# A change to a kernel

A Trainium2 kernel in raw Bass. Each change is traced through the code before it is run; then its result is given, and at the end why.

## The inputs

From the reference program:

~~~python
D_MODEL = 1024
BATCH = 1
SEQ = 1024
DEPTH = 1
DA_HEADS = 4
DA_HEAD_DIM = 64
DA_V_DIM = 2 * DA_HEAD_DIM
DA_QK_WIDTH = DA_HEADS * 2 * DA_HEAD_DIM
DA_WIDTH = DA_HEADS * DA_V_DIM
Q_BLOCK = 128
HB_HEADS = 4
HB_HEAD_DIM = 64
HB_WIDTH = HB_HEADS * HB_HEAD_DIM
MAX_NEG_LOGIT = 80.0
GC_HEADS = 4
GC_KEY_DIM = 32
GC_VAL_DIM = 64
GC_KEY_WIDTH = GC_HEADS * GC_KEY_DIM
GC_WIDTH = GC_HEADS * GC_VAL_DIM
GC_GATE_RANK = 16
GC_GATE_NORMALIZER = 16.0
CHUNK = 64
N_BRANCH = 3
D_FF = 4 * D_MODEL
N_MOD = 6
EPS = 1e-6
IN_SIZES = (DA_QK_WIDTH, DA_QK_WIDTH, DA_WIDTH,
            HB_WIDTH, HB_WIDTH, HB_WIDTH, HB_WIDTH, HB_WIDTH,
            GC_KEY_WIDTH, GC_KEY_WIDTH, GC_WIDTH, GC_WIDTH,
            GC_GATE_RANK, GC_GATE_RANK,
            N_BRANCH * D_MODEL)
D_IN = (2 * DA_QK_WIDTH + DA_WIDTH + 5 * HB_WIDTH + 2 * GC_KEY_WIDTH + 2 * GC_WIDTH
        + 2 * GC_GATE_RANK + N_BRANCH * D_MODEL)
DEPTH_2 = 2
HEAD_DIM = 64
ROPE_THETA = 500000.0
GRID_W = 64
def setup_inputs(seed=0):
    out = dict(first_inputs(seed))
    for name, value in second_inputs(seed + 1).items():
        if name != "x":
            out[name + "_2"] = value
    return out
def setup_inputs(seed=0):
    import zlib
    import numpy as np
    out = dict(_drawn_inputs(seed))
    spreads = {}
    factors = {'diff_subln_g': 4.325,
     'hgrn_norm_g': 4.165,
     'gla_gate_b': 4.848,
     'gla_norm_g': 4.706,
     'norm_mix_2': 2.85,
     'even_gmlp_norm_2': 4.384,
     'even_b_spatial_2': 4.292,
     'odd_cq_norm_2': 8.0,
     'odd_ckv_norm_2': 8.0,
     'odd_dq_norm_2': 8.0,
     'odd_dk_norm_2': 8.0,
     'final_norm_2': 2.837}
    for name, (base, spread) in spreads.items():
        noise = np.random.default_rng([zlib.crc32(name.encode()), seed]).standard_normal(out[name].shape)
        drawn = base * np.exp(spread * noise) if base else spread * noise
        out[name] = __import__('jax').numpy.asarray(drawn.astype(out[name].dtype))
    for name, factor in factors.items():
        out[name] = (out[name] * factor).astype(out[name].dtype)
    return out
~~~

## The kernel

This version passes the check below. Parts that the changes do not touch are left out, as marked.

~~~python
import concourse.bass as bass
from concourse import mybir
from concourse.alu_op_type import AluOpType as ALU
from contextlib import ExitStack
import numpy as np
F32 = mybir.dt.float32
F32R = mybir.dt.float32r
U32 = mybir.dt.uint32
U8 = mybir.dt.uint8
ACT = mybir.ActivationFunctionType
AX = mybir.AxisListType
P = 128
S = 1024
# ... lines 14 to 16 left out
HALF = 512
# ... lines 18 to 23 left out
class Stage:
# ... lines 25 to 32 left out
    def sb(self, name, shape, dt=F32):
        return self.ctx.enter_context(self.nc.sbuf_tensor(f"{self.name}_{name}", shape, dt))
    def ps(self, name, shape):
        return self.ctx.enter_context(self.nc.psum_tensor(f"{self.name}_{name}", shape, F32))
    def sem(self, name):
        self.sems.append(self.nc.alloc_semaphore(f"{self.name}_{name}"))
        return self.sems[-1]
# ... lines 40 to 43 left out
        self.eng, self.sem, self.n, self.base = eng, sem, 0, 0
# ... lines 45 to 93 left out
def twin_buffer(nc, ctx, name, shape):
    with nc.sbuf_tensor(f"{name}_r", shape, F32R) as reduced:
        pass
    return ctx.enter_context(nc.sbuf_tensor(name, shape, F32)), reduced
# ... lines 98 to 221 left out
def norm_stage(nc, m, name, src, gain, out=None):
    with Stage(nc, name) as st:
# ... lines 224 to 226 left out
        TP = st.ps("tp", [P, 2, KD, P])
# ... lines 228 to 306 left out
    def __init__(self, st, units, maps, scale, bias=None):
# ... lines 308 to 440 left out
def gemm_stage(nc, m):
    with Stage(nc, "even_gemm") as st:
# ... lines 443 to 452 left out
        A, TP = st.ps("acc", [P, 4, HALF]), st.ps("tp", [P, 2, HALF])
# ... lines 454 to 460 left out
        params = [(cos, m["cos_even"]), (sin, m["sin_even"])]
# ... lines 462 to 464 left out
        def _(sp):
# ... lines 466 to 468 left out
            for t_, src in params:
# ... lines 470 to 492 left out
        def _(pe):
            pe.wait_ge(m["ident_in"], 16)
            for n in range(N + 1):
                if n < N:
# ... lines 497 to 503 left out
                    for k in range(KD):
                        if n == 0 and k % 4 == 0:
                            pe.wait_ge(first_split, k // 4 + 1)
                        ins = three_passes(pe, A[:, n % 4, 0:WIDE], [h[:, k, toks] for h in (h_high, h_low)],
# ... lines 508 to 521 left out
        def _(act):
# ... lines 523 to 525 left out
            for n in range(N + 1):
                if n < N:
# ... lines 528 to 531 left out
                    act.activation(x[:, n % 3, 0:WIDE], A[:, n % 4, 0:WIDE], ACT.Copy).then_inc(x_in, 1)
# ... lines 533 to 540 left out
        def _(dve):
# ... lines 542 to 551 left out
            dve.wait_ge(par_in, 16 * len(params))
# ... lines 553 to 562 left out
def odd_gemm_stage(nc, m):
    with Stage(nc, "odd_gemm") as st:
# ... lines 565 to 586 left out
        A, TP, CT = st.ps("acc", [P, 4, HALF]), st.ps("tp", [P, 2, HALF]), st.ps("ct", [P, 2, HALF])
# ... lines 588 to 600 left out
        params = list(zip(trig, (m["cos_row"], m["sin_row"], m["cos_col"], m["sin_col"])))
        params += [(gq, m["odd_dq_norm_2"]), (gk, m["odd_dk_norm_2"]), (gcq, m["odd_cq_norm_2"]),
# ... lines 603 to 611 left out
        def _(sp):
            for s_ in range(2):
# ... lines 614 to 618 left out
                if s_ == 0:
                    for t_, src in params:
# ... lines 621 to 643 left out
        def _(pe):
            pe.wait_ge(m["ident_in"], 16)
            def tile(g, s_, t):
# ... lines 647 to 653 left out
                for k in range(KD):
                    ins = three_passes(pe, A[:, g % 4, 0:widths[s_]], [h[:, k, toks] for h in (h_high, h_low)],
# ... lines 656 to 688 left out
        def _(act):
# ... lines 690 to 708 left out
            for t in range(NT):
                act.wait_ge(low_done, t + 1)
                act.activation(low[:, t, :], A[:, t % 4, 0:LOW], ACT.Copy)
                if t:
                    act.wait_ge(low_sq, t)
                act.activation(junk[:, 0:QR], A[:, t % 4, 0:QR], ACT.Square, accum_out=ssl[:, 0, t:t + 1])
                act.activation(junk[:, QR:QR + KR], A[:, t % 4, QR:QR + KR], ACT.Square, accum_out=ssl[:, 1, t:t + 1])\
# ... lines 716 to 721 left out
            for n in range(N + 1):
                if n < N:
# ... lines 724 to 727 left out
                    act.activation(x[:, n % 3, :], A[:, (NT + n) % 4, 0:WIDE], ACT.Copy).then_inc(x_in, 1)
                    if n:
                        act.wait_ge(root_in, n)
                    act.activation(sq6, A[:, (NT + n) % 4, 0:NB * P], ACT.Square).then_inc(sq_in, 1)
# ... lines 732 to 748 left out
        def _(dve):
# ... lines 750 to 764 left out
            dve.wait_ge(par_in, 16 * len(params))
            for a in range(2):
                for tables, angle in ((turned_cos, trig[2 * a]), (turned_sin, trig[2 * a + 1])):
                    for table, g in zip(tables, (gq, gk)):
                        cols = slice(32 * a, 32 * a + 32)
                        dve.tensor_tensor(table[:, :, cols].rearrange("p t (b c) -> p t b c", b=2),
                                          angle[:, :].rearrange("p (t c) -> p t c", c=16).unsqueeze(2)
                                          .to_broadcast([P, NT, 2, 16]),
                                          g[:, cols].rearrange("p (b c) -> p b c", b=2).unsqueeze(1)
# ... lines 774 to 826 left out
def mla_gemm_stage(nc, m, slot):
    with Stage(nc, "mla_gemm") as st:
        G, W, RO = 4, 96, 32
# ... lines 830 to 838 left out
        A, TP = st.ps("acc", [P, 4, HALF]), st.ps("tp", [P, 2, 2 * G, P])
# ... lines 840 to 866 left out
        def _(pe):
            for n in range(N + 1):
                if n < N:
# ... lines 870 to 873 left out
                    for k in range(2):
                        three_passes(pe, A[:, b, 0:KN], [c[:, k, toks] for c in (c_high, c_low)],
                                     [v[:, g, k * KN:(k + 1) * KN] for v in (w_high, w_low)], k == 0, k == 1)
                    three_passes(pe, A[:, b + 1, :], [c[:, 2, toks] for c in (c_high, c_low)],
# ... lines 878 to 890 left out
        def _(act):
            for n in range(N + 1):
                if n < N:
# ... lines 894 to 898 left out
                    act.activation(x[:, n % 3, 0:KN], A[:, b, 0:KN], ACT.Copy)
                    act.activation(x[:, n % 3, KN:], A[:, b + 1, :], ACT.Copy).then_inc(x_in, 1)
# ... lines 901 to 920 left out
def heads_stage(nc, m, kind):
    with Stage(nc, kind) as st:
# ... lines 923 to 940 left out
        TP = st.ps("turned", [P, 2, 4, P])
# ... lines 942 to 948 left out
        LOADS = 6 if mla else 2
# ... lines 950 to 986 left out
        def _(pe):
            for n in range(-1, N + 1):
                if n + 1 < N:
# ... lines 990 to 1001 left out
                    for half in range(2):
                        cols = slice(half * HALF, (half + 1) * HALF)
                        for j, (q_, k_) in enumerate(passes):
                            for hd in range(2):
                                r = slice(64 * hd, 64 * hd + 64)
                                ins = pe.matmul(SA[:, 2 * hd + half, :], q_[r, :], k_[r, cols], start=j == 0,
# ... lines 1008 to 1136 left out
def even_stage(nc, m):
    with Stage(nc, "even") as st:
# ... lines 1139 to 1153 left out
        SA, TP = st.ps("scores", [P, 4, HALF]), st.ps("turned", [P, 2, 4, P])
# ... lines 1155 to 1473 left out
def diff_gemm_stage(nc, m):
    with Stage(nc, "diff_gemm") as st:
# ... lines 1476 to 1484 left out
        A = st.ps("acc", [P, 4, HALF])
# ... lines 1486 to 1521 left out
        def _(pe):
            for n in range(N):
# ... lines 1524 to 1529 left out
                for k in range(KD):
# ... lines 1531 to 1539 left out
                    ins = three_passes(pe, A[:, n % 4, :], left, right, k == 0, k == KD - 1)
                ins.then_inc(done, 1)
        @block.scalar
        def _(act):
# ... lines 1544 to 1551 left out
            for n in range(N):
# ... lines 1553 to 1555 left out
                act.activation(x[:, n % KEEP, :], A[:, n % 4, :], ACT.Copy).then_inc(x_in, 1)
# ... lines 1557 to 1571 left out
def diff_stage(nc, m):
    with Stage(nc, "diff") as st:
# ... lines 1574 to 1587 left out
        TP = st.ps("turned", [P, 2, 4, P])
# ... lines 1589 to 1618 left out
        def _(pe):
            for n in range(-1, N + 2):
                if n + 1 < N:
# ... lines 1622 to 1630 left out
                    for half in range(2):
                        cols = slice(half * HALF, (half + 1) * HALF)
                        for j, (q_, k_) in enumerate(passes):
                            for mp in range(2):
                                r = slice(64 * mp, 64 * mp + 64)
                                ins = pe.matmul(SA[:, 2 * mp + half, :], q_[r, :], k_[r, cols], start=j == 0, stop=j == 2)
# ... lines 1637 to 1769 left out
def out_norm_stage(nc, m, name, src, gain, gate=None, scale=None, shift=None, turned=range(KD), keep=None, layer=None, ahead=None, o_turned_in=None,
                   halves=False):
    with Stage(nc, name) as st:
# ... lines 1773 to 1783 left out
        TP, Y, TH = st.ps("tp", [P, 2, KD, P]), st.ps("y_ps", [P, 2, HALF]), st.ps("th", [P, KD, P])
# ... lines 1785 to 1901 left out
        def _(dve):
# ... lines 1903 to 1912 left out
            def add(t, half):
                n, cols = 2 * t + half, slice(half * HALF, (half + 1) * HALF)
# ... lines 1915 to 1923 left out
                if gate is not None:
                    dve.tensor_tensor(h[:, t % 2, cols], Y[:, half, :], gt[:, cols], ALU.mult).then_inc(y_free, 1)
                    dve.wait_ge(y_free, n + 1)
                    dve.tensor_tensor(x[:, t % KEEP, cols], x[:, t % KEEP, cols], h[:, t % 2, cols], ALU.add)\
                       .then_inc(added, 1)
                else:
                    dve.tensor_tensor(x[:, t % KEEP, cols], x[:, t % KEEP, cols], Y[:, half, :], ALU.add).then_inc(y_free, 1)
# ... lines 1931 to 1977 left out
def mlp_stage(nc, m):
    with Stage(nc, "mlp") as st:
        TURNS, F = 8, 4
# ... lines 1981 to 1994 left out
        w2 = [t.rearrange("p (k n) -> p k n", k=F) for t in (w_high[:, 1, :], buf_r[:, 1, :])]
# ... lines 1996 to 2025 left out
        def _(pe):
            def hidden(i):
                pe.wait_ge(w_split, i * 2 + 1)
                for n in range(NZ):
# ... lines 2030 to 2032 left out
                    for k in range(KD):
                        if n == 0 and k % 2 == 0:
                            pe.wait_ge(first_split, k // 2 + 1)
                        cols, toks = slice(f * P, (f + 1) * P), slice(th * HALF, (th + 1) * HALF)
                        ins = three_passes(pe, Z[:, n % 4, :], [w[:, k, cols] for w in w1],
# ... lines 2038 to 2040 left out
            def output(i, n, half, t):
                if n >= 4:
                    pe.wait_ge(y_free, i * NY + (n - 3))
                for k in range(F):
# ... lines 2045 to 2048 left out
                    toks, cols = slice(t * P, (t + 1) * P), slice(half * HALF, (half + 1) * HALF)
                    ins = three_passes(pe, Y[:, n % 4, :], [u[:, k, toks] for u in (u_high, u_low)],
                                       [w[:, k, cols] for w in w2], k == 0, k == F - 1)
# ... lines 2052 to 2114 left out
        def _(dve):
# ... lines 2116 to 2135 left out
            def add(i, n, half, t):
                cols = slice(half * HALF, (half + 1) * HALF)
                dve.wait_ge(y_done, i * NY + (n + 1))
                dve.tensor_tensor(y[:, n % 2, :], Y[:, n % 4, :], gt[:, cols], ALU.mult).then_inc(y_free, 1)
                dve.wait_ge(y_free, i * NY + (n + 1))
                dve.tensor_tensor(x[:, t, cols], x[:, t, cols], y[:, n % 2, :], ALU.add).then_inc(added, 1)
# ... lines 2142 to 2255 left out
            dve.tensor_scalar(ss[:, :, :], ss[:, :, :], 1.0 / C, EPS, ALU.mult, ALU.add).then_inc(root_in, 1)
            dve.wait_ge(root, 1)
            step(dve.reciprocal(ss[:, :, :], ss[:, :, :]))
            step(dve.tensor_tensor(v, v, ss[:, :, :].unsqueeze(3).to_broadcast([P, NT, G, C]), ALU.mult))
            dve.tensor_tensor(z[:, :, W2:2 * W2], z[:, :, W2:2 * W2],
                              gn[:, :].unsqueeze(1).to_broadcast([P, NT, W2]), ALU.mult).then_inc(v_ready, 1)
            for g in range(G):
                dve.wait_ge(mixed, g + 1)
                u = z[:, :, g * C:(g + 1) * C]
                dve.scalar_tensor_tensor(m["oN"][:, :, 768 + g * C:768 + (g + 1) * C],
                                         M[:, g % 2, :].rearrange("p (t c) -> p t c", c=C), bs[:, g:g + 1], u,
                                         ALU.add, ALU.mult).then_inc(gated, 1)
def scans_stage(nc, m):
    MAX_NEG_LOGIT = 80.0
    with Stage(nc, "scans") as st:
        NC, LEVELS, KEEP = S // P, 8, 3
        HEADS, DK, VW = (4, 2, 2), (32, 64, 64), (256, 128, 128)
        OFF, GOFF = (768, 512, 640), (0, 256, 384)
        LEV0, NTU = (0, 32, 48, 64), 6
        first = m["ring"].take(2)
        buf, buf_r, ready = m["ring"].buf, m["ring"].buf_r, m["ring"].ready
        h_high = buf_r[:, 2:4, :].rearrange("p a n -> p (a n)").rearrange("p (k s) -> p k s", k=KD)
        h_low = m["hT_r"]
        T = st.sb("T", [P, 2, 3, S])
        V0 = st.sb("V0", [P, NT, 256])
        V12, V12_r = twin_buffer(nc, st.ctx, "scans_V12", [P, NT, 256])
        V = (V0[:, :, :], V12[:, :, 0:P], V12[:, :, P:2 * P])
        stg = st.sb("stg", [P, KEEP, HALF])
        c, c_r = twin_buffer(nc, st.ctx, "scans_c", [P, 2, S])
        E = st.sb("E", [P, 2, S])
        KQ, KQ_r = twin_buffer(nc, st.ctx, "scans_KQ", [P, 2, S])
        AT = m["oN"][:, :, 0:4 * P]
        dec = st.sb("dec", [P, 2, NC])
        ss = st.sb("ss", [P, NT, 4])
        masks = st.sb("masks", [P, LEVELS, P], U8)
        restart = st.sb("restart", [P, S], U8)
        own = (st.sb("own32", [P, 256]), st.sb("own64", [P, P]))
# ... lines 2293 to 2299 stand in the diff
            return ps.rearrange("p a n -> p (a n)").rearrange("p (c v) -> p c v", v=256)
        (par_in, t_done, t_in, n_done, n_in, gate_mm, mags, logs, neg_k, keys, spans, spans_e, kend, kt_turned, kn_in,
         kv_done, kv_used, qe_exp, inter_ready, inter_done, inter_used, x_ready, x_exp, kq_ready, lev_done, sel_done,
         intra_done, out_done, root_in, root, stepped, acted, lb_in, q_ready, g_in, g_ready, bg_done,
         bg_out, h_cast, h_split, rank_in, pair_in, first_cast, first_split, w_cast, w_split) = (
            st.sem(x) for x in (
                "par_in", "t_done", "t_in", "n_done", "n_in", "gate_mm", "mags", "logs", "neg_k", "keys", "spans",
                "spans_e", "kend", "kt_turned", "kn_in", "kv_done", "kv_used", "qe_exp", "inter_ready", "inter_done",
                "inter_used", "x_ready", "x_exp", "kq_ready", "lev_done", "sel_done", "intra_done", "out_done",
                "root_in", "root", "stepped", "acted", "lb_in", "q_ready", "g_in", "g_ready", "bg_done",
                "bg_out", "h_cast", "h_split", "rank_in", "pair_in", "first_cast", "first_split", "w_cast", "w_split"))
        w_in = [st.sem(f"w_in{b}") for b in range(2)]
        stored = [st.sem(f"stored{b}") for b in range(KEEP)]
# ... lines 2313 to 2319 stand in the diff
                 for n in range(NT if what == "N" else 2 * len(cols))]
        STAGED = [("gla", 0, 0, t) for t in range(NT)] + [tile for tile in TILES if tile[0] != "T"]
        def split_after(b):
            at, found = 0, []
            for j, (what, x, cols) in enumerate(LOADS):
                count = NT if what == "N" else 2 * len(cols)
                if j == 0 and b == count - 1:
                    found += [1, 2]
                if j >= 2 and b == at + count // 2 - 1 and j + 1 < len(LOADS):
                    found.append(j + 1)
                at += count
            return found
        def halves_of(high, low, n):
            return [v.rearrange("p (k n) -> p k n", n=n) for v in (high, low)]
        def region(j):
            r, size = (j - 1) % 2, KD * P * len(LOADS[j][2])
            return buf_r[:, r, SLOT // 2:SLOT // 2 + size], buf_r[:, r, 0:size], buf[:, r, 0:size]
        flat_c, flat_k = c_r[:, :, :].rearrange("p a n -> p (a n)"), KQ_r[:, :, :].rearrange("p a n -> p (a n)")
        rank_raw = V12[:, 0, :]
        FIRST = ((flat_k, flat_c, c[:, :, :].rearrange("p a n -> p (a n)"), 256),
                 (V12_r[:, 1, :], V12_r[:, 0, :], rank_raw, 32),
                 (m["oN_r"][:, 4:8, :].rearrange("p t n -> p (t n)"), m["oN_r"][:, 0:4, :].rearrange("p t n -> p (t n)"),
                  m["oN"][:, 0:4, :].rearrange("p t n -> p (t n)"), HALF),
                 (buf_r[:, 1, :], buf_r[:, 0, :], buf[:, 0, :], HALF))
        PRO, KV = (24.0, 42.0, 42.0), (7.0, 6.0, 6.0)
        MID, LEV = (1.7, 0.0, 0.0), (4.5, 8.0, 8.0)
        COST = {"T": 0.681 * KD, "N": 0.681 * KD, "gate": 0.681 * KD}
        ends, total = [], 0.0
        for tile in TILES:
            total += COST[tile[0]]
            ends.append(total)
        def upto(us):
            return sum(1 for e in ends if e <= us + 1e-6)
        def turn_start(u):
            return sum(PRO[:u]) + sum(KV[:u]) + sum(LEVELS * (MID[x] + LEV[x]) for x in range(u))
        def point(u, what, lv=0):
            us = turn_start(u)
            if what == "pro":
                return us + PRO[u]
            if what == "kv":
                return us + PRO[u] + KV[u]
            return us + PRO[u] + KV[u] + (lv + 1) * (MID[u] + LEV[u])
        def last_of(what, u):
            return max(b for b, tile in enumerate(TILES) if tile[0] == what and (what == "N" or tile[1] == u)) + 1
        def last_tile(j):
            return max(b for b, tile in enumerate(TILES) if tile[2] == j) + 1
        def chunks(ap):
            return ap.rearrange("p (c n) -> p c n", n=P)
        @block.sync
        def _(sp):
            def slots(row, k, n):
                return m["w_all"][row, :, 0:k * n].rearrange("p (k n) -> p k n", k=k)
            sp.dma_start(FIRST[0][2].rearrange("p (k n) -> p k n", n=256), slots(12, KD, 288)[:, :, 0:256])\
              .then_inc(ready[first % RING], 16)
# ... lines 2374 to 2379 stand in the diff
                for of in range(2):
                    sp.dma_start(FIRST[3][2].rearrange("p (k n) -> p k n", n=HALF)[:, :, (2 * of + x) * P:(2 * of + x + 1) * P],
                                 m["w_hgrn"][x, :, :].rearrange("p (k n) -> p k n", k=KD)[:, :, (3 + of) * P:(4 + of) * P])\
                      .then_inc(pair_in, 16)
            def load(j):
                what, x, cols = LOADS[j]
                n = P * len(cols)
                to = region(j)[2].rearrange("p (k n) -> p k n", n=n)
                sp.wait_ge(bg_done, last_tile(max(j - 2, 0)))
                if what == "gate":
                    branch, q = divmod(x, 4)
                    src = slots(14 + branch + 4 * (q // 2), KD, HALF)[:, :, (q % 2) * n:(q % 2 + 1) * n]
                else:
                    src = m["w_hgrn"][x - 1, :, :].rearrange("p (k n) -> p k n", k=KD)[:, :, cols[0] * P:cols[0] * P + n]
                sp.dma_start(to, src).then_inc(w_in[(j - 1) % 2], 16)
            def load_values():
                sp.wait_ge(bg_done, last_tile(len(LOADS) - 2))
                for h in range(4):
                    sp.dma_start(buf[:, 0, :].rearrange("p (k n) -> p k n", k=KD)[:, :, h * P:(h + 1) * P],
                                 m["w_diff"][h, :, :].rearrange("p (k n) -> p k n", k=KD)[:, :, 2 * P:3 * P])\
                      .then_inc(m["v_in"], 16)
            staged = 0
            def store(width, dst):
                sp.dma_start(dst, stg[:, staged % KEEP, 0:width]).then_inc(stored[staged % KEEP], 16)
            for t in range(NT):
                sp.wait_ge(n_in, t + 1)
                store(256, m["gs"][t * P:(t + 1) * P, 0:256])
                staged += 1
            for b, (what, x, j, n) in enumerate(TILES):
                for later in range(1, len(LOADS)):
                    if last_tile(max(later - 2, 0)) == b + 1:
                        load(later)
                if last_tile(len(LOADS) - 2) == b + 1:
                    load_values()
                if what == "T":
                    continue
                sp.wait_ge(bg_out, b + 1)
                if what == "N":
                    store(256, m["gs"][n * P:(n + 1) * P, 256:512])
                else:
                    store(HALF, m["gates"][2 * x + n // 2, :, (n % 2) * HALF:(n % 2 + 1) * HALF])
                staged += 1
            for b in range(KEEP):
                sp.wait_ge(stored[b], 16 * len(range(b, len(STAGED), KEEP)))
        @block.gpsimd
        def _(pool):
            for b in range(len(TILES)):
                for later in split_after(b):
                    high, low, raw = region(later)
                    pool.wait_ge(w_cast, later)
                    pool.tensor_tensor(low, raw, high.bitcast(F32), ALU.subtract).then_inc(w_split, 1)
        @block.tensor
        def _(pe):
            at = [0, 0, 0.0]
            def background(us):
                while at[0] < len(TILES) and at[2] < us - 1e-6:
                    b, k = at[0], at[1]
                    what, x, j, n = TILES[b]
                    width = P * len(LOADS[j][2]) if j else HALF
                    w = halves_of(FIRST[3][0], FIRST[3][1], HALF) if what == "N" else halves_of(*region(j)[0:2], width)
                    if k == 0:
                        if n == 0:
                            if what == "N":
                                pe.wait_ge(first_split, 4)
                            else:
                                pe.wait_ge(w_split, j)
                        if b >= 2:
                            pe.wait_ge(bg_out, b - 1)
                    if what == "N":
                        left, right = [h[:, k, n * P:(n + 1) * P] for h in (h_high, h_low)], [v[:, k, :] for v in w]
                    else:
                        o, toks = (n // 2) * P, slice((n % 2) * HALF, (n % 2 + 1) * HALF)
                        left, right = [v[:, k, o:o + P] for v in w], [h[:, k, toks] for h in (h_high, h_low)]
                    ins = three_passes(pe, G[:, b % 2, :], left, right, k == 0, k == KD - 1)
                    at[2] += COST[what] / KD
                    at[1] = (k + 1) % KD
# ... lines 2456 to 2463 stand in the diff
                if n == 0 or n == 4:
                    pe.wait_ge(first_split, which + 1)
                if n < 2:
                    pe.wait_ge(h_split, 2 * n + 2)
                if n >= 4:
                    pe.wait_ge(t_in, n - 3)
                for k in range(KD):
                    ins = three_passes(pe, A[0:width, n % 4, :], [v[:, k, o:o + width] for v in w],
                                       [h[:, k, (n % 2) * HALF:(n % 2 + 1) * HALF] for h in (h_high, h_low)],
                                       k == 0, k == KD - 1)
                ins.then_inc(t_done, 1)
            wn = halves_of(FIRST[2][0], FIRST[2][1], HALF)
            pe.wait_ge(first_split, 3)
# ... lines 2477 to 2486 stand in the diff
                for k in range(KD):
                    ins = three_passes(pe, B[:, t % 2, :], [h[:, k, t * P:(t + 1) * P] for h in (h_high, h_low)],
                                       [v[:, k, :] for v in wn], k == 0, k == KD - 1)
                ins.then_inc(n_done, 1)
            for u in range(3):
                gla, H = u == 0, HEADS[u]
                Tu, Vu = T[:, u % 2, :, :], V[u]
                background(point(u, "pro"))
                if not gla:
                    background(ends[last_of("N", u) - 1])
                for d in range(2):
                    pe.wait_ge(kend, 2 * u + d + 1)
                    for t in range(NC):
                        ins = pe.transpose(A[:, 2 * d + t // 4, (t % 4) * P:(t % 4 + 1) * P],
                                           E[:, d, t * P:(t + 1) * P], m["ident"][:])
                    ins.then_inc(kt_turned, 1)
                if gla:
                    pe.wait_ge(n_in, NT)
                else:
                    pe.wait_ge(bg_out, last_of("N", u))
                for d in range(2):
                    pe.wait_ge(kn_in, 2 * u + d + 1)
                    if d:
                        pe.wait_ge(kv_used, 2 * u + 1)
                    for t in range(NC):
                        to = B8[:, t, :] if not gla else quarter(B[:, :, :] if t < 4 else A[:, 2 * d:2 * d + 2, :])[:, t % 4, :]
                        ins = pe.matmul(to, KQ[:, d, t * P:(t + 1) * P], Vu[:, t, :], start=True, stop=True)
                    ins.then_inc(kv_done, 1)
                background(point(u, "kv"))
                pe.wait_ge(inter_ready, u + 1)
                for t in range(NC):
                    to = B8[:, t, :] if not gla else quarter(B[:, :, :] if t < 4 else A[:, 0:2, :])[:, t % 4, :]
                    o = 256 if gla else P
                    pe.matmul(to, E[:, 0, t * P:(t + 1) * P], AT[:, t, 0:o], start=True, stop=False)
                    ins = pe.matmul(to, E[:, 1, t * P:(t + 1) * P], AT[:, t, o:2 * o], start=False, stop=True)
                ins.then_inc(inter_done, 1)
                if gla:
                    pe.wait_ge(inter_used, 1)
                for lv in range(LEVELS):
                    pe.wait_ge(kq_ready, u * LEVELS + lv + 1)
                    right = Tu[:, 0, :] if lv == 0 else KQ[:, 1, :]
                    for pair in range(H // 2):
# ... lines 2529 to 2531 left out
                        for t in range(NC):
                            cc = slice(t * P, (t + 1) * P)
                            for h in range(2):
                                r = slice(DK[u] * (2 * pair + h), DK[u] * (2 * pair + h + 1))
                                ins = pe.matmul(A[:, 2 * h + t // 4, (t % 4) * P:(t % 4 + 1) * P],
                                                KQ[r, 0, cc], right[r, cc], start=True, stop=True)
# ... lines 2538 to 2541 left out
                for t in range(NC):
                    for h in range(H):
                        to = B8[:, t, 64 * h:64 * h + 64] if not gla else \
                            quarter(B[:, :, :] if t < 4 else A[:, 0:2, :])[:, t % 4, 64 * h:64 * h + 64]
# ... lines 2546 to 2551 left out
        def _(act):
            step = Steps(act, acted)
            taken = [0]
            def drain(to):
                while taken[0] < min(to, len(TILES)):
                    b = taken[0]
                    what, x, j, n = TILES[b]
                    act.wait_ge(bg_done, b + 1)
                    if what == "T":
                        if x == 2 and n == 0:
                            act.wait_ge(out_done, 1)
                        act.activation(T[:, x % 2, LOADS[j][2][n // 2], (n % 2) * HALF:(n % 2 + 1) * HALF], G[:, b % 2, :],
                                       ACT.Copy).then_inc(bg_out, 1)
                    else:
                        s_ = STAGED.index((what, x, j, n))
                        if what == "N":
                            act.activation(V12[:, n, :], G[:, b % 2, 0:256], ACT.Copy)
                        act.wait_ge(stored[s_ % KEEP], 16 * (s_ // KEEP))
                        width, src = (HALF, G[:, b % 2, :]) if what == "gate" else (256, G[:, b % 2, 256:512])
                        act.activation(stg[:, s_ % KEEP, 0:width], src, ACT.Copy).then_inc(bg_out, 1)
                    for later in split_after(b):
                        high, low, raw = region(later)
                        act.wait_ge(w_in[(later - 1) % 2], 16 * ((later - 1) // 2 + 1))
                        act.wait_ge(bg_done, last_tile(max(later - 2, 0)))
                        act.activation(high, raw, ACT.Copy).then_inc(w_cast, 1)
                    taken[0] += 1
            def cast_h(q):
                toks = slice(q * 2 * P, (q + 1) * 2 * P)
                act.activation(h_high[:, :, toks], m["hT"][:, :, toks], ACT.Copy).then_inc(h_cast, 1)
            def cast_first(which, sem, count):
                high, low, raw, n = FIRST[which]
                act.wait_ge(sem, count)
                act.activation(high, raw, ACT.Copy).then_inc(first_cast, 1)
            cast_h(0)
            cast_h(1)
            cast_first(0, ready[first % RING], 16 * (first // RING + 1))
            cast_h(2)
            cast_h(3)
            cast_first(1, rank_in, 16)
# ... lines 2591 to 2597 stand in the diff
                j, hh = n // 2, slice((n % 2) * HALF, (n % 2 + 1) * HALF)
# ... lines 2599 to 2605 stand in the diff
                act.activation(V[0][:, t, :], B[:, t % 2, 0:256], ACT.Copy)
                if t >= KEEP:
                    act.wait_ge(stored[t % KEEP], 16 * (t // KEEP))
                act.activation(stg[:, t % KEEP, 0:256], B[:, t % 2, 256:512], ACT.Copy).then_inc(n_in, 1)
            m["ring"].release(act)
            for u in range(3):
                gla = u == 0
                Tu, q0 = T[:, u % 2, :, :], upto(turn_start(u))
                q1 = upto(point(u, "pro"))
                if not gla:
                    q1 = max(q1, last_of("N", u))
                def part(x):
                    return q0 + (q1 - q0) * x // 6
                if not gla:
                    drain(last_of("T", u))
                    act.wait_ge(bg_out, last_of("T", u))
                    act.activation(Tu[:, 0, :], Tu[:, 0, :], ACT.Silu).then_inc(q_ready, 1)
                    drain(part(1))
                    act.wait_ge(root_in, u)
                    act.activation(ss[:, :, 0:HEADS[u - 1]], ss[:, :, 0:HEADS[u - 1]], ACT.Sqrt).then_inc(root, 1)
                    drain(part(2))
                act.wait_ge(mags, u + 1)
                step(act.activation(E[:, :, :], E[:, :, :], ACT.Exp, scale=-1.0))
                if not gla:
                    step(act.activation(KQ[:, :, :], KQ[:, :, :], ACT.Exp))
                    for d in range(2):
                        o = 2 * (u - 1) + d
                        last = act.activation(KQ[:, d, :], KQ[:, d, :], ACT.Ln, bias=1.0, scale=lb[:, o:o + 1])
                    step(last)
                act.activation(E[:, :, :], E[:, :, :], ACT.Ln, bias=1.0).then_inc(logs, 1)
                drain(part(3 if gla else 4))
                if not gla:
                    act.wait_ge(neg_k, u)
                    act.activation(Tu[:, 1:3, :], Tu[:, 1:3, :], ACT.Exp, scale=-1.0).then_inc(keys, 1)
                act.wait_ge(spans, u + 1)
                step(act.activation(E[:, :, :], E[:, :, :], ACT.Exp))
                act.activation(dec[:, :, :], dec[:, :, :], ACT.Exp).then_inc(spans_e, 1)
                drain(q1)
                for d in range(2):
                    act.wait_ge(kt_turned, 2 * u + d + 1)
                    act.activation(KQ[:, d, :], A[:, 2 * d:2 * d + 2, :].rearrange("p a n -> p (a n)"), ACT.Copy)\
                       .then_inc(kn_in, 1)
                step(act.activation(E[:, :, :], c[:, :, :], ACT.Exp))
                act.nop().then_inc(qe_exp, 1)
                drain(upto(point(u, "kv")))
                for lv in range(1, LEVELS):
                    for d in range(2):
                        act.wait_ge(x_ready, 2 * (u * (LEVELS - 1) + lv - 1) + d + 1)
                        act.activation(E[:, d, :], E[:, d, :], ACT.Exp).then_inc(x_exp, 1)
                    drain(upto(point(u, "lv", lv - 1)))
                for b in range(KEEP):
                    done = [s_ for s_, tile in enumerate(STAGED) if s_ % KEEP == b
                            and tile[0] == ("gla" if gla else "N")]
                    act.wait_ge(stored[b], 16 * (max(done) // KEEP + 1))
                cg = c[:, :, :].rearrange("p a n -> p (a n)")[:, 0:NT * VW[u]]
                act.dma_start(cg.rearrange("p (t v) -> p t v", v=VW[u]),
                              m["gs"][:, GOFF[u]:GOFF[u] + VW[u]].rearrange("(t p) v -> p t v", p=P)).then_inc(g_in, 16)
                act.wait_ge(g_in, 16 * (u + 1))
                act.activation(cg, cg, ACT.Silu).then_inc(g_ready, 1)
                drain(upto(point(u, "lv", LEVELS - 1)))
            act.wait_ge(root_in, 3)
            act.activation(ss[:, :, 0:2], ss[:, :, 0:2], ACT.Sqrt).then_inc(root, 1)
            drain(len(TILES))
# ... lines 2669 to 2674 stand in the diff
                dve.tensor_tensor(h_low[:, :, toks], m["hT"][:, :, toks], h_high[:, :, toks].bitcast(F32), ALU.subtract)\
                   .then_inc(h_split, 1)
            def low_first(which):
                high, low, raw, n = FIRST[which]
                dve.wait_ge(first_cast, which + 1)
                dve.tensor_tensor(low, raw, high.bitcast(F32), ALU.subtract).then_inc(first_split, 1)
            low_h(0)
            low_h(1)
            low_first(0)
            low_h(2)
            low_h(3)
            low_first(1)
            low_first(2)
            dve.wait_ge(par_in, 16 * len(params))
            step(dve.tensor_copy(masks[:].rearrange("p l n -> p (l n)"), E[:, 0, :]))
            step(dve.tensor_copy(restart[:], E[:, 1, :]))
            dve.tensor_tensor(lbx[:], lbx[:], lbx[:], ALU.subtract).then_inc(lb_in, 1)
            dve.wait_ge(lb_in, 2)
            step(dve.reciprocal(om[:], lb[:]))
            step(dve.tensor_tensor(lb[:], lb[:], om[:], ALU.mult))
            step(dve.tensor_tensor(lb[:], lb[:], lb[:], ALU.subtract))
            step(dve.tensor_scalar(om[:], lb[:], -1.0, 1.0, ALU.mult, ALU.add))
            low_first(3)
            for u in range(3):
                gla, H, W = u == 0, HEADS[u], VW[u]
                Tu, Vu = T[:, u % 2, :, :], V[u]
                if not gla:
                    dve.wait_ge(bg_out, last_of("T", u))
                    z = Tu[:, 1:3, :]
                    dve.tensor_scalar(KQ[:, :, :], z, -1.0, MAX_NEG_LOGIT, ALU.mult, ALU.min)
                    kf, kb = Tu[:, 1, :], Tu[:, 2, :]
                else:
                    for n in range(4):
                        dve.wait_ge(gate_mm, n + 1)
                        step(dve.tensor_scalar(c[:, n // 2, (n % 2) * HALF:(n % 2 + 1) * HALF], A[:, n, :],
                                               b2[:, n // 2:n // 2 + 1], None, ALU.add))
                    z = c[:, :, :]
                    kf = kb = Tu[:, 1, :]
                dve.scalar_tensor_tensor(E[:, :, :], z, -1.0, z, ALU.mult, ALU.max).then_inc(mags, 1)
                dve.wait_ge(mags, u + 1)
                if not gla:
                    dve.wait_ge(q_ready, u)
                else:
                    dve.wait_ge(t_in, 8)
                step(dve.tensor_scalar(Tu[:, 0, :], Tu[:, 0, :], DK[u] ** -0.5, None, ALU.mult))
                dve.wait_ge(logs, u + 1)
                if not gla:
                    step(dve.scalar_tensor_tensor(KQ[:, :, :], z, 0.0, KQ[:, :, :], ALU.min, ALU.add))
                    step(dve.tensor_tensor(KQ[:, :, :], KQ[:, :, :], E[:, :, :], ALU.subtract))
                    dve.scalar_tensor_tensor(z, z, 0.0, E[:, :, :], ALU.max, ALU.add).then_inc(neg_k, 1)
                    la = KQ
                else:
                    step(dve.scalar_tensor_tensor(E[:, :, :], z, 0.0, E[:, :, :], ALU.min, ALU.subtract))
                    step(dve.tensor_scalar(E[:, :, :], E[:, :, :], 1.0 / 16.0, None, ALU.mult))
                    la = E
                dve.tensor_tensor_scan(c[:, 0, :], restart[:], la[:, 0, :], 0.0, ALU.mult, ALU.add)
                step(dve.tensor_tensor_scan(c[:, 1, ::-1], restart[:], la[:, 1, ::-1], 0.0, ALU.mult, ALU.add))
                tops = (chunks(c[:, 0, :])[:, :, P - 1:P], chunks(c[:, 1, :])[:, :, 0:1])
                for d in range(2):
                    dve.tensor_copy(dec[:, d, :].unsqueeze(2), tops[d])
                    last = dve.tensor_tensor(chunks(E[:, d, :]), tops[d].to_broadcast([P, NC, P]), chunks(c[:, d, :]),
                                             ALU.subtract)
                last.then_inc(spans, 1)
                if not gla:
                    dve.wait_ge(keys, u)
                    for d, k in ((0, kf), (1, kb)):
                        o = 2 * (u - 1) + d
                        step(dve.tensor_scalar(k, k, om[:, o:o + 1], None, ALU.mult))
                dve.wait_ge(spans_e, u + 1)
                for d, k in ((0, kf), (1, kb)):
                    dve.tensor_tensor(E[:, d, :], E[:, d, :], k, ALU.mult).then_inc(kend, 1)
                for d in range(2):
                    dve.wait_ge(kv_done, 2 * u + d + 1)
                    s_ = AT[:, :, d * W:(d + 1) * W]
                    edge = 0 if d == 0 else NC - 1
                    dve.memset(s_[:, edge, :], 0.0)
                    mine = own[0 if gla else 1][:, :].unsqueeze(1)
                    if gla:
                        lo, hi = ((slice(0, 4), slice(1, 5)), (slice(0, 3), slice(5, 8))) if d == 0 else \
                            ((slice(1, 4), slice(0, 3)), (slice(0, 4), slice(3, 7)))
                        for (src, dst_), ps in ((lo, B[:, :, :]), (hi, A[:, 2 * d:2 * d + 2, :])):
                            last = dve.tensor_tensor(s_[:, dst_, :], quarter(ps)[:, src, :],
                                                     mine.to_broadcast([P, src.stop - src.start, W]), ALU.mult)
# ... lines 2758 to 2770 left out
                dve.tensor_tensor(KQ[:, 0, :], kf, kb, ALU.add).then_inc(kq_ready, 1)
                dve.wait_ge(inter_done, u + 1)
                if gla:
                    dve.tensor_copy(dst[:, 4:8, :], quarter(A[:, 0:2, :])).then_inc(inter_used, 1)
# ... lines 2775 to 2794 left out
                def select(lv, pair):
                    for h in range(2 * pair, 2 * pair + 2):
                        n = LEV0[u] + lv * H + h
                        dve.wait_ge(lev_done, n + 1)
                        src = A[:, 2 * (h % 2):2 * (h % 2) + 2, :].rearrange("p a (c n) -> p (a c) n", n=P)
# ... lines 2800 to 2807 left out
                for lv in range(1, LEVELS):
# ... lines 2809 to 2818 left out
                    x, f, b, o = (halves(v, size) for v in (E[:, 0, :], kf, kb, KQ[:, 0, :]))
# ... lines 2820 to 2822 left out
                    else:
                        dve.tensor_tensor(KQ[:, 0, :], E[:, 0, :], kf, ALU.mult)
                    dve.wait_ge(x_exp, e + 2)
                    dve.tensor_tensor(KQ[:, 1, :], E[:, 1, :], Tu[:, 0, :], ALU.mult).then_inc(kq_ready, 1)
# ... lines 2827 to 2829 left out
                if gla:
# ... lines 2831 to 2833 left out
                    step(dve.tensor_tensor(dst[:, 4:8, :], dst[:, 4:8, :], quarter(A[:, 0:2, :]), ALU.add))
# ... lines 2835 to 2838 left out
                sq = KQ[:, :, :].rearrange("p a n -> p (a n)")[:, flat].rearrange("p (t v) -> p t v", v=W)
# ... lines 2840 to 2854 left out
def moe_stage(nc, m, layer):
    with Stage(nc, f"moe{layer}") as st:
# ... lines 2857 to 2877 left out
        TP, AP_ = st.ps("xt_ps", [P, 4, P]), st.ps("at_ps", [P, 4, P])
        G, U, Y = st.ps("g_ps", [P, 2, HALF]), st.ps("u_ps", [P, 2, HALF]), st.ps("y_ps", [P, 2, HALF])
# ... lines 2880 to 3282 left out
def layouts(a):
# ... lines 3284 to 3291 left out
    w1, w2 = a["mlp_w1"][0], a["mlp_w2"][0]
    d["w_mlp"] = np.stack([s for c in range(0, 4 * D, HALF)
                           for s in (slot_of(w1[:, c:c + HALF], KD, HALF), slot_of(w2[c:c + HALF, :], 4, D))])
# ... lines 3295 to 3316 left out
    d["lb_logits"] = np.ascontiguousarray(a["hgrn_lb_logits"][0].reshape(2, 2, P).transpose(2, 1, 0).reshape(P, 4))
    d["gate_w2"] = np.ascontiguousarray(a["gla_gate_w2"][0].transpose(1, 0, 2).reshape(16, 2 * P))
    d["gate_b"] = np.ascontiguousarray(a["gla_gate_b"][0].T)
# ... lines 3320 to 3336 left out
~~~

## The check

Each version is built for the chip and then run in the instruction-level simulator with its race detector on. The run must end, and the outputs must be finite and agree with the reference within bounds. A version can fail by a data race, a semaphore race, a deadlock, NaN or inf, wrong values, a read of memory that it has not written, or a refusal by the build. The simulator fills memory that was never written with NaN and refuses most reads of bytes that still belong to an earlier tile. The race detector takes semaphore waits and drains, with what follows from them, as order. Queue order serves between TensorE's matmuls and transposes, except in the row-tile case below; on another engine it does not order a compute instruction's write after an earlier compute instruction's read, whatever the distance. It also counts as data races, when nothing orders them, two engines on one PSUM bank and 32-partition quadrant, reads included; two matmuls from different row tiles of one tiling mode into one bank and quadrant; and two Pool instructions in which different Q7 cores both read or both write the same 16 partitions, the cores being counted from each operand's start partition. A wait on an engine's compute instruction covers its earlier compute instructions. Most reads of SBUF or PSUM bytes last written under another tensor's name are refused, padding included.

## Change 1, to the kernel above

~~~diff
--- before.py
+++ after.py
@@ -2293,7 +2293,8 @@
         gn = (st.sb("gn_gla", [P, 64]), st.sb("gn_hgrn", [P, 64]))
         wait_taker = st.sb("wait_taker", [P, 1])
         lbx, lb, om = st.sb("lbx", [P, 4]), st.sb("lb", [P, 4]), st.sb("om", [P, 4])
-        w2, b2 = st.sb("w2", [16, 2 * P]), st.sb("b2", [P, 2])
+        w2, b2 = st.sb("w2", [32, 2 * P]), st.sb("b2", [P, 2])
+        w2_clear = st.sem("w2_clear")
         A, B, G = st.ps("A", [P, 4, HALF]), st.ps("B", [P, 2, HALF]), st.ps("G", [P, 2, HALF])
         B8 = B[:, :, :].rearrange("p a n -> p (a n)").rearrange("p (c v) -> p c v", v=P)
         def quarter(ps):
@@ -2313,7 +2314,8 @@
         block = st.block()
         params = [(E[:, 0, :], m["levels"]), (E[:, 1, :], m["restart"]), (own[0][:], m["own32"]),
                   (own[1][:], m["own64"]), (gn[0][:], m["gla_norm_g"]), (gn[1][:], m["hgrn_norm_g"]),
-                  (lbx[:], m["lb_logits"]), (w2[:], m["gate_w2"]), (b2[:], m["gate_b"])]
+                  (lbx[:], m["lb_logits"]), (b2[:], m["gate_b"])]
+        params += [(w2[16 * d:16 * d + 16, d * P:(d + 1) * P], m["gate_w2"][:, d * P:(d + 1) * P]) for d in range(2)]
         LOADS = (("N", 0, (0,)), ("T", 1, (0, 1)), ("T", 1, (2,)), ("gate", 0, (0, 1)), ("gate", 1, (0, 1)),
                  ("T", 2, (0, 1)), ("T", 2, (2,))) + tuple(("gate", g, (0, 1)) for g in range(2, 12))
         TILES = [(what, x, j, n) for j, (what, x, cols) in enumerate(LOADS)
@@ -2374,6 +2376,7 @@
             sp.dma_start(rank_raw.rearrange("p (k n) -> p k n", n=32), slots(12, KD, 288)[:, :, 256:288]).then_inc(rank_in, 16)
             sp.dma_start(FIRST[2][2], m["w_all"][13, :, :]).then_inc(ready[(first + 1) % RING], 16)
             m["ring"].issued += 2
+            sp.wait_ge(w2_clear, 1)
             for t, src in params:
                 sp.dma_start(t, src).then_inc(par_in, 16)
             for x in range(2):
@@ -2456,8 +2459,8 @@
                     if at[1] == 0:
                         ins.then_inc(bg_done, 1)
                         at[0] = b + 1
-            cols = [(0, 0, P), (0, P, P), (1, 0, 16), (1, 16, 16)]
-            for n in range(8):
+            cols = [(0, 0, P), (0, P, P), (1, 0, 32)]
+            for n in range(6):
                 which, o, width = cols[n // 2]
                 w = halves_of(*FIRST[which][0:2], FIRST[which][3]) if which == 0 else \
                     halves_of(FIRST[1][0], FIRST[1][1], 32)
@@ -2477,10 +2480,10 @@
             pe.wait_ge(par_in, 16 * len(params))
             for t in range(NT):
                 if t == 2:
-                    pe.wait_ge(t_in, 8)
+                    pe.wait_ge(t_in, 6)
                     for n in range(4):
                         pe.matmul(A[:, n, :], w2[:, (n // 2) * P:(n // 2 + 1) * P],
-                                  KQ[0:16, n // 2, (n % 2) * HALF:(n % 2 + 1) * HALF], start=True, stop=True)\
+                                  KQ[0:32, 0, (n % 2) * HALF:(n % 2 + 1) * HALF], start=True, stop=True)\
                           .then_inc(gate_mm, 1)
                 if t >= 2:
                     pe.wait_ge(n_in, t - 1)
@@ -2591,7 +2594,7 @@
             cast_first(2, ready[(first + 1) % RING], 16 * ((first + 1) // RING + 1))
             act.wait_ge(lb_in, 1)
             act.activation(lb[:], lbx[:], ACT.Exp).then_inc(lb_in, 1)
-            for n in range(8):
+            for n in range(6):
                 if n == 4:
                     cast_first(3, pair_in, 64)
                 act.wait_ge(t_done, n + 1)
@@ -2599,7 +2602,7 @@
                 if j < 2:
                     act.activation(T[:, 0, j, hh], A[:, n % 4, :], ACT.Copy).then_inc(t_in, 1)
                 else:
-                    act.activation(KQ[0:16, j - 2, hh], A[0:16, n % 4, :], ACT.Copy).then_inc(t_in, 1)
+                    act.activation(KQ[0:32, 0, hh], A[0:32, n % 4, :], ACT.Copy).then_inc(t_in, 1)
             m["ring"].release(act)
             for t in range(NT):
                 act.wait_ge(n_done, t + 1)
@@ -2669,6 +2672,7 @@
         @block.vector
         def _(dve):
             step = Steps(dve, stepped)
+            dve.memset(w2[:], 0.0).then_inc(w2_clear, 1)
             def low_h(q):
                 toks = slice(q * 2 * P, (q + 1) * 2 * P)
                 dve.wait_ge(h_cast, q + 1)
~~~

### Trace

1. The hunks, in order.
 - `w2` grows from 16 to 32 partitions, still 2P columns. A semaphore `w2_clear` is added.
 - `params` loses the single `(w2[:], m["gate_w2"])` entry and gains two block entries: `w2[0:16, 0:128]` and `w2[16:32, 128:256]`.
 - SP waits `w2_clear` ≥ 1 before the parameter DMAs.
 - PE projection loop: `cols` becomes three entries, the last `(1, 0, 32)`, and the trips go from 8 to 6.
 - PE gate matmuls: the wait becomes `t_in` ≥ 6, and the right operand becomes `KQ[0:32, 0, ...]` for every n.
 - ACT evacuation loop: 6 trips.
 - ACT rank evacuation: target `KQ[0:32, 0, hh]` from `A[0:32, n % 4, :]`.
 - DVE: `dve.memset(w2[:], 0.0)` comes first, incrementing `w2_clear`.

2. Space and declaration of `w2`. A tile's cost is its bytes per partition, and `[32, 256]` fp32 takes 1 KiB per partition, as `[16, 256]` did. There is no growth in SBUF. `w2_clear` is one more semaphore, made by the same `st.sem` as the others.

3. Does anything write or read `w2` in the wrong order? Its writers are the memset over partitions 0-31 and then two DMAs. SP issues the DMAs after `sp.wait_ge(w2_clear, 1)`, and the increment is attached to the memset itself, so it means completion. The two DMAs write disjoint partitions, 0-15 and 16-31. PE reads after `pe.wait_ge(par_in, 16 * len(params))`. The list now has 7 + 1 + 2 = 10 entries, so the wait is for 160, the full count, and SP loops over the same list. The DVE wait on `par_in` uses the same expression. The memset waits on nothing, so SP cannot be stuck there. All 32 rows are written under the name `w2` before the read. Closed.

4. Is the block-diagonal arithmetic right? `gate_w2` in `layouts` is `transpose(1, 0, 2).reshape(16, 2 * P)`, so columns d*128 to d*128+127 belong to direction d. With `w2[:, (n // 2) * P:...]`, n = 0, 1 picks columns 0-127: rows 0-15 hold direction 0 and rows 16-31 are zero. For n = 2, 3, columns 128-255 hold zeros in rows 0-15 and direction 1 in rows 16-31. The right operand must then hold both ranks on 32 partitions. FIRST[1] has 32 columns per k, formerly taken as 0:16 and 16:32 for j = 2 and 3, so a width of 32 at offset 0 gives rank 0 on rows 0-15 and rank 1 on rows 16-31. The products match the old ones provided the 32 rows of KQ are finite.

5. PE projection loop by hand.
 - n = 0: `which` 0, waits `first_split` ≥ 1 and `h_split` ≥ 2, writes bank 0 of A.
 - n = 3: columns 128-255, bank 3.
 - n = 4: `cols[2]` = (1, 0, 32), waits `first_split` ≥ 2 and `t_in` ≥ 1, writes `A[0:32, 0, :]`. ACT's first evacuation of bank 0 is done.
 - n = 5: waits `t_in` ≥ 2 and writes bank 1.
 
 `t_done` ends at 6, and ACT's last wait is `t_done` ≥ 6. The operand `v[:, k, 0:32]` of FIRST[1] lies inside its 32 columns. Output partitions 0-31 match the 32 stationary columns. Closed.

6. ACT loop by hand. n = 0..3 write T slots 0 and 1. n = 4 runs `cast_first(3, pair_in, 64)`, then writes `KQ[0:32, 0, 0:512]`; n = 5 writes `KQ[0:32, 0, 512:1024]`. Could the write to KQ race with the readers of `flat_k`, the high half of FIRST[0]? PE reads it for n = 0..3, and `act.wait_ge(t_done, 5)` follows those matmuls, which complete in program order as the Trainium skill's TensorE page states. DVE read it in `low_first(0)`, which precedes `first_split` ≥ 1, which PE waited for. PE later reads the 32 rows as `KQ`, the name under which ACT wrote them. All elements read are written. Closed.

7. Gate matmuls. `pe.wait_ge(t_in, 6)` is met after ACT's sixth increment. By then banks 0-3 of A have been evacuated (n = 4, 5 reused banks 0 and 1). The four matmuls write A banks 0-3 with K = 32 from partition 0 on both operands. The concurrent work on B uses other banks. `gate_mm` reaches 4, and DVE waits for 1 to 4. Closed.

8. Who else counts `t_in`? The increments are the two branches of ACT's loop, one per trip, now over `range(6)`. ACT's other evacuations increment `n_in`, `bg_out`, `kn_in` and so on. So the total is 6. The waits are:
 - PE: `n - 3` for n = 4, 5, which is 1 and 2.
 - PE: 6 before the gate matmuls.
 - DVE, in the first turn, u = 0: `else: dve.wait_ge(t_in, 8)`, just before `step(dve.tensor_scalar(Tu[:, 0, :], Tu[:, 0, :], DK[u] ** -0.5, ...))`.
 
 The diff's only DVE hunk is the memset, so that 8 stands. It needs 8 against a total of 6.

9. Could another increment supply the missing two? All of ACT's code up to the first turn is printed, and after the loop its `then_inc` targets in turn u = 0 are others: `step`'s semaphore, `logs`, `spans_e`, `kn_in`, `qe_exp`, `x_exp`, `g_in`, `g_ready`, `bg_out`, `w_cast`. PE, SP and Pool show none on `t_in`. The left-out lines of PE and DVE stand at points beyond a wait that depends on DVE passing this one. PE reaches `pe.wait_ge(kend, 1)` and DVE increments `kend` only after the blocked wait. ACT gets `mags` 1, runs the Exp and Ln, increments `logs`, then waits at `act.wait_ge(spans, 1)`, which DVE also gives later. SP and Pool can go only as far as background tiles allow. Every engine stops.

10. Is anything met before that wait? DVE's path there is `low_h`, `low_first`, the par_in wait, the lb steps with `lb_in` ≥ 2, `low_first(3)` (given by ACT's `cast_first(3)` at n = 4), four `gate_mm` waits and `mags`. Each is satisfied, and the new accesses of steps 3 to 7 are ordered and initialised. No race, NaN or bad operand precedes it.

11. Weighing. The new operand layout, clear and counts on PE, ACT and SP hold together. One consumer was left at the old count: DVE waits for `t_in` 8 while only 6 increments exist. That is certain on every schedule and is met in the first turn of the scans stage. The forecast is a hang with DVE at that wait.

Verdict before the run: it deadlocks (chance of passing: 2 in 100).

### Result

The version deadlocked.

~~~text
DeadlockException: Deadlock detected!
simulate(): machine quiescent with 62 timeline(s) still parked — deadlock:
  core 0 I-1235: parked on SemWait { wait: SyncWait { sync_type: semaphore, id: 160, ant_name: Some("scans_bg_out"), wait_mode: sem_ge_imm, wait_value: Some(3), wait_reg: None }, receive_overhead_ns: 29 }
  core 0 I-1253: parked on Dev
~~~

## Trying a fix

Step 8 found it: DVE waits for `t_in` 8 where ACT supplies 6. The message's `scans_bg_out` wait for 3 follows: ACT's `drain(part(3))` stops at 2, before the `spans` wait of step 9. The second entry, I-1253, is cut.

~~~diff
--- before.py
+++ after.py
@@ -2720,5 +2720,5 @@
                     dve.wait_ge(q_ready, u)
                 else:
-                    dve.wait_ge(t_in, 8)
+                    dve.wait_ge(t_in, 6)
                 step(dve.tensor_scalar(Tu[:, 0, :], Tu[:, 0, :], DK[u] ** -0.5, None, ALU.mult))
                 dve.wait_ge(logs, u + 1)
~~~

Six is the full count of ACT's loop, so DVE goes on only after all four writes to T and both writes to KQ, and the turn proceeds to `spans` and `kend`. The other printed `t_in` waits, 1, 2 and 6, already fit. No space or semaphore is added. The remaining risk is a fault later in the stage that the hang hid, or the values of the block-diagonal product; the layout in `w2` appears right. Chance of passing: 94 in 100.

The patched version passed the check.

The pass confirms that a wait for 6 can end and orders enough, and that no second fault stood behind the hang in the simulator; the patched version was not run on a chip. The patch cures the fault: the wait is again the full count of ACT's loop, with no order added and no part of the change given up.

## Why change 1 failed

A wait for at least a count can end only if the increments issued add up to that count. Before change 1 the loop made eight trips, so 8 was its full total and the DVE wait was met. The Trainium skill's page on debugging hangs names unsatisfiable semaphore waits among the usual causes of a hang, so a chip would hang too (not run).

The trace in hindsight. The forecast of a deadlock was right, and step 8 decided it. Step 9 is false where it says "PE reaches `pe.wait_ge(kend, 1)`". PE stops earlier, in `background(point(0, "pro"))`: four tiles count 21.792, below 24.0, so tile 4 begins and waits for `bg_out` ≥ 3, while ACT has drained only 2. SP waits for the same value at its tile 2. The root of the deadlock is unchanged by this. The patched version passed with only the DVE wait altered, which bears out, for the simulator, the conclusions of steps 3 to 7 on `w2`, `par_in`, the 32-row `KQ` operand and the block-diagonal product.

To carry over. When a change shortens a loop that increments a semaphore, recount the total and compare it with every wait on that semaphore on every engine, including engines whose code the diff touches only elsewhere.
